# A change to a kernel

A Trainium2 kernel in raw Bass. Each change is traced through the code before it is run; then its result is given, and at the end why.

## The inputs

From the reference program:

~~~python
D_MODEL = 1024
BATCH = 1
SEQ = 512
DEPTH = 1
DEC_BATCH = 8
DEC_SEQ = 16
PAST_LEN = 512
CHUNK = 64
QBLOCK = 128
DA_HEADS = 4
DA_DV = D_MODEL // 2 // DA_HEADS
DA_DH = DA_DV // 2
DA_QK = DA_HEADS * 2 * DA_DH
DA_WIDTH = DA_HEADS * DA_DV
GDN_HEADS = 4
GDN_DV = D_MODEL // 2 // GDN_HEADS
GDN_DK = GDN_DV
GDN_WIDTH = GDN_HEADS * GDN_DV
GDN_QKV = GDN_HEADS * (2 * GDN_DK + GDN_DV)
CONV_W = 4
IN_COLS = 2 * DA_QK + DA_WIDTH + GDN_QKV + 2 * GDN_HEADS + GDN_WIDTH
MIX_WIDTH = DA_WIDTH + GDN_WIDTH
X_HEADS = 4
X_DH = D_MODEL // X_HEADS
N_MEM = 256
N_GROUPS = 4
E_PER_GROUP = 8
N_EXPERTS = N_GROUPS * E_PER_GROUP
TOP_K = 2
D_EXPERT = 256
NORM_EPS = 1e-6
NEG_INF = -1e30
kernel_name = 'hybrid_diffattn_gdn_hmoe_stream_step'
~~~

The reference program's inputs, by name, type and shape:

~~~text
x_prompt: float32 [1, 512, 1024]
x_sample: float32 [8, 16, 1024]
cache_diff_k: float32 [1, 8, 512, 4, 128]
cache_diff_v: float32 [1, 8, 512, 4, 128]
state_gdn_conv: float32 [1, 8, 3, 1536]
state_gdn: float32 [1, 8, 4, 128, 128]
cache_mem_k: float32 [1, 8, 256, 4, 256]
cache_mem_v: float32 [1, 8, 256, 4, 256]
mem_prompt: float32 [1, 256, 1024]
g_mix: float32 [1, 1024]
w_in: float32 [1, 1024, 3592]
lam_q1: float32 [1, 64]
lam_k1: float32 [1, 64]
lam_q2: float32 [1, 64]
lam_k2: float32 [1, 64]
g_subln: float32 [1, 128]
conv_w: float32 [1, 4, 1536]
a_log: float32 [1, 4]
dt_bias: float32 [1, 4]
g_gdn_out: float32 [1, 128]
w_out: float32 [1, 1024, 1024]
g_cross: float32 [1, 1024]
g_mem: float32 [1, 1024]
w_ck: float32 [1, 1024, 1024]
w_cv: float32 [1, 1024, 1024]
w_cq: float32 [1, 1024, 1024]
w_co: float32 [1, 1024, 1024]
g_ffn: float32 [1, 1024]
w_grp: float32 [1, 1024, 4]
b_grp: float32 [1, 4]
w_rt: float32 [1, 1024, 32]
b_rt: float32 [1, 32]
w_gate: float32 [1, 32, 1024, 256]
w_up: float32 [1, 32, 1024, 256]
w_down: float32 [1, 32, 256, 1024]
g_final: float32 [1024]
~~~

## The kernel

This version passes the check below. Parts that the changes do not touch are left out, as marked.

~~~python
from contextlib import ExitStack
import numpy as np
import concourse.bass as bass
from concourse import mybir
F32 = mybir.dt.float32
U32 = mybir.dt.uint32
ALU = mybir.AluOpType
ACT = mybir.ActivationFunctionType
AX = mybir.AxisListType
P = 128
D = 1024
KC = D // P
NT = 5
NTP = 4
SEQ = 512
NB = 8
TB = 16
PAST = 512
H = 4
MEM = 256
CONV = 4
# ... lines 22 to 29 left out
EPS = 1e-6
BIG = 1.0e30
LAM_INIT = 0.8 - 0.6
GW = 3 + SEQ + NB * (TB + 3)
GS = 3 + SEQ
def constant_columns():
    p = np.arange(P)[:, None]
    f = np.arange(P)[None, :]
# ... lines 38 to 43 stand in the diff
    cols["low_p"] = np.where(f < p, 0.0, -BIG)
    cols["low_s"] = np.where((f < p) & same, 0.0, -BIG)
    cols["up_p"] = np.where(f >= p, 0.0, -BIG)
    cols["up_s"] = np.where((f >= p) & same, 0.0, -BIG)
# ... lines 48 to 50 left out
    cols["stream_off"] = np.repeat(np.where(np.arange(NB)[:, None] == f // TB, 0.0, -BIG).reshape(1, -1), P, 0)
    cols["stream_row"] = (p // TB == np.arange(NB)[None, :]) * 1.0
    row = np.arange(P)
    h, m, q = row // 32, (row // 16) % 2, row % 16
    cols["pick"] = (h * 16 + q)[:, None] == np.arange(64)[None, :]
    cols["map0"] = (m == 0)[:, None]
    cols["map1"] = (m == 1)[:, None]
# ... lines 58 to 64 stand in the diff
    cols["iota32"] = np.repeat(np.arange(NE)[None] * 1.0, P, 0)
    cols["block"] = np.repeat(np.arange(BLKPAD + 1)[None] * 1.0, P, 0)
    cols["pair"] = p + P * np.arange(TOPK * NT)[None, :] + 1
    cols["slot0"] = np.repeat(CAP * np.arange(NBLK)[None] * 1.0, P, 0)
    cols["iota_cap"] = np.repeat(np.arange(CAP)[None] * 1.0, P, 0)
    slot = np.arange(CAP)[:, None] + CAP * np.arange(NBLK)[None]
# ... lines 71 to 78 left out
NCONST = _at
class Steps:
    def __init__(self, sem, name, names):
        self.groups = []
        self.of = {}
        for i, group in enumerate(names.split("|")):
            group = group.split()
            self.groups.append([sem(f"{name}{i or ''}"), len(group), 0])
# ... lines 87 to 89 left out
    def arm(self, eng):
        for sem, n, _ in self.groups:
            eng.sem_inc(sem, 2 * n)
    def __getitem__(self, name):
        return self.groups[self.of[name][0]][0]
    def after(self, it, name):
        i, k = self.of[name]
        n = self.groups[i][1]
        return it * n + (k + 1 + 2 * n)
    def step(self, name):
        i, k = self.of[name]
        group = self.groups[i]
        assert group[2] % group[1] == k, (name, k, group)
        group[2] += 1
        return group[0]
def weight_jobs():
# ... lines 106 to 111 left out
    mix = [("mix", t, n) for n in range(2) for t in range(NT)]
    memory = [("mk", t, n) for n in range(2) for t in range(2)] + [("mv", t, n) for n in range(2) for t in range(2)]
    return {"project": project, "mix": mix, "memory": memory, "cq": wide("cq", KC),
            "co": [("co", t, n) for n in range(2) for t in range(NTP)] + [("co", NTP, n) for n in range(2)]}
JOBS = weight_jobs()
ORDER = [job for group in ("project", "mix", "memory", "cq", "co") for job in JOBS[group]]
JOB_BANK = [n % (2 if job[0] in ("conv", "gz", "gab") else 4) for n, job in enumerate(ORDER)]
def bank_before(n):
    return max((m for m in range(n) if JOB_BANK[m] == JOB_BANK[n]), default=None)
# ... lines 121 to 129 stand in the diff
    ["dq", "dk", "dv", "conv0", "conv1", "conv2", "gz"] + [f"da{b}" for b in range(NB)]
    + ["mix0", "mix1", "mk0", "mk1", "mv0", "mv1", "cq0", "cq1"] + [f"x{b}" for b in range(NB)]
):
    UNIT[_u] = _n
WSLOT = 6 * D
def unit_of(job):
    what, a, b = job
    if what == "conv":
        return UNIT[f"conv{a // 4}"]
    if what in ("mix", "mk", "mv"):
# ... lines 140 to 142 left out
    return None if what in ("gab", "co") else UNIT[what]
# ... lines 144 to 149 left out
def build_encoder_step(nc, a):
    ctx = ExitStack()
    with ctx:
        def sb(name, shape, dt=F32):
            return ctx.enter_context(nc.sbuf_tensor("sb_" + name, shape, dt))
        def sem(name):
            return ctx.enter_context(nc.semaphore(name))
        def steps(name, names):
            return Steps(sem, name, names)
        const = sb("const", [P, NCONST])
        x_buf = sb("x", [P, NT * D])
        x = x_buf[:, :].rearrange("p (t d) -> p t d", t=NT)
        act_a = sb("act_a", [P, KC, NT * P])
        act_b = sb("act_b", [P, KC * NT * P])
        attn = sb("attn", [P, 3 * NT * 512])
        conv = sb("conv", [P, 12 * GW])
        gz = sb("gz", [P, NT, 512])
        W = sb("W", [P, 2, WSLOT])
        scr = sb("scr", [P, 3, D])
        small = sb("small", [P, 768])
        gains = sb("gains", [P, 4, KC])
# ... lines 171 to 173 left out
        def C(name, h=None):
            at, n = CONST_AT[name]
            v = const[:, at:at + n]
            return v if h is None else v.unsqueeze(1).to_broadcast([P, h, n])
        free = [0]
        def little(n):
            free[0] += n
            assert free[0] <= 768
            return small[:, free[0] - n:free[0]]
        ident = C("ident")
        dq = attn[:, 0:2560].rearrange("p (h t) -> p h t", h=H)
        dk = attn[:, 2560:5120].rearrange("p (h t) -> p h t", h=H)
        dv = attn[:, 5120:7680].rearrange("p (t c) -> p t c", t=NT)
        dk_tok = act_b[:, 0:2560].rearrange("p (t c) -> p t c", t=NT)
        cv = conv[:, :].rearrange("p (m c) -> p m c", m=12)
# ... lines 189 to 194 stand in the diff
        s_w = [sem(f"w_loaded{k}") for k in range(2)]
        s_kv = [sem(f"kv_loaded{k}") for k in range(2)]
        s_hist = sem("conv_history_loaded")
        s_job = sem("jobs_computed")
        s_taken = {"act": sem("jobs_taken_by_act"), "dve": sem("jobs_taken_by_dve")}
        s_out = sem("outputs_stored")
        n_out = [0]
        def taken(n):
            return s_taken[evacuator(n)]
        def taken_count(n):
            return TAKEN[evacuator(n)][n]
        def all_taken(eng, last):
            for e in ("act", "dve"):
                if TAKEN[e][last]:
# ... lines 209 to 265 stand in the diff
            return W[:, n % 2, 0:4096].rearrange("p (c n) -> p c n", c=KC)
        spare = [W[:, 0, 4096:], W[:, 1, 4096:]]
        s_co = [sem(f"w_co_loaded{n}") for n in range(2)]
        def co_chunk(n, c):
            return spare[c // 4][:, 512 * (c % 4):512 * (c % 4) + 512] if n == 0 else conv[:, 512 * c:512 * c + 512]
        def run_jobs(pe, names, src, between=None, only=None):
            at = -1
            for n, job in enumerate(ORDER):
                what, ja, jb = job
# ... lines 275 to 278 left out
                if what == "co" and ja == NTP:
                    pe.wait_ge(xs_act["o"], xs_act.after(NB - 1, "o"))
# ... lines 281 to 286 left out
                if m is not None:
                    pe.wait_ge(taken(m), taken_count(m))
# ... lines 289 to 312 left out
        def take_jobs(me, eng, names, dst, between=None, only=None):
            at = -1
            for n, job in enumerate(ORDER):
                if job[0] not in names or evacuator(n) != me or (only is not None and n not in only):
                    continue
                at += 1
                if between is not None:
                    between(at)
                eng.wait_ge(s_job, n + 1)
                for i, (o, b, scale) in enumerate(dst(job, bank[JOB_BANK[n]])):
                    if job[0] in ("mix", "co"):
                        ins = nc.vector.tensor_tensor(o, b, o, ALU.add)
                    elif me == "act":
                        ins = nc.scalar.mul(o, b, scale) if scale != 1.0 else nc.scalar.copy(o, b)
                    elif scale != 1.0:
                        ins = nc.vector.tensor_scalar(o, b, scale, None, ALU.mult)
                    else:
                        ins = nc.vector.tensor_copy(o, b)
                ins.then_inc(s_taken[me], 1)
        def project_dst(job, b):
            what, ja, jb = job
# ... lines 334 to 379 left out
        s_small = sem("small_loaded")
# ... lines 381 to 391 left out
        N_SMALL = 16 * (4 + 2 + 2 + CONV + 1)
# ... lines 393 to 395 left out
        def prep_dve_a(dve):
            p_dve.arm(dve)
            dve.wait_ge(s_small, N_SMALL)
            dve.wait_ge(s_const, 16)
            l4 = lam4.rearrange("p (a b c) -> p a b c", a=2, b=2)
            nc.vector.tensor_tensor(l4[:, :, 0, :], l4[:, :, 0, :], l4[:, :, 1, :], ALU.mult).then_inc(p_dve.step("lam0"), 1)
            dve.wait_ge(p_dve["lam0"], p_dve.after(0, "lam0"))
            nc.vector.tensor_reduce(lamp, l4[:, :, 0, :], AX.X, ALU.add).then_inc(p_dve.step("lam1"), 1)
            dve.wait_ge(p_act["lam"], p_act.after(0, "lam"))
            nc.vector.scalar_tensor_tensor(nlam, lame[:, 1:2], -LAM_INIT, lame[:, 0:1], ALU.add, ALU.subtract).then_inc(p_dve.step("nlam"), 1)
            dve.wait_ge(p_dve["nlam"], p_dve.after(0, "nlam"))
            nc.vector.tensor_tensor(row_sign, C("map1"), nlam, ALU.mult).then_inc(p_dve.step("sign"), 1)
            dve.wait_ge(p_dve["sign"], p_dve.after(0, "sign"))
            nc.vector.tensor_tensor(row_sign, row_sign, C("map0"), ALU.add).then_inc(p_dve.step("sign2"), 1)
            nc.vector.tensor_scalar(gdn_g[:, 0:128], gdn_g[:, 0:128], 1.0 - LAM_INIT, None, ALU.mult).then_inc(p_dve.step("gsub"), 1)
            dve.wait_ge(p_pe["hist"], p_pe.after(0, "hist"))
            for b in range(NB):
                ins = nc.vector.tensor_copy(cv[:, :, GS + 19 * b:GS + 19 * b + 3],
                                            bank[7][:, 0:288].rearrange("p (m r) -> p m r", m=12)[:, :, 3 * b:3 * b + 3])
            ins.then_inc(p_dve.step("hist"), 1)
# ... lines 416 to 419 left out
            nc.scalar.activation(nexp_a, alog, ACT.Exp).then_inc(p_act.step("ea"), 1)
        def prep_pe_a(pe):
# ... lines 422 to 427 stand in the diff
        def prep_pe_b(pe):
            for t in range(NT):
                pe.wait_ge(taken(ORDER.index(("dk", t, 0))), taken_count(ORDER.index(("dk", t, 0))))
                if t >= 2:
                    pe.wait_ge(p_dve[f"kT{t - 2}"], p_dve.after(0, f"kT{t - 2}"))
                else:
                    pe.wait_ge(n_dve["mix"][f"ev{NT - 1}b"], n_dve["mix"].after(0, f"ev{NT - 1}b"))
# ... lines 435 to 446 left out
        def turn_k_dve(dve):
            for t in range(NT):
                dve.wait_ge(p_pe[f"kT{t}"], p_pe.after(0, f"kT{t}"))
                nc.vector.tensor_copy(dk[:, :, t * P:(t + 1) * P], quarters(bank[4 + t % 2])).then_inc(p_dve.step(f"kT{t}"), 1)
# ... lines 451 to 607 left out
        def head_norm_dve(dve, s, s_act, s_pool, t, b, gain, osq, on, part=None):
            if part != 1:
                dve.wait_ge(s_act["sq"], s_act.after(t, "sq"))
                nc.vector.tensor_reduce(oss, h4(osq), AX.X, ALU.add).then_inc(s.step("ss"), 1)
# ... lines 612 to 618 left out
            nc.gpsimd.tensor_scalar(oss, oss, 1.0 / P, EPS, ALU.mult, ALU.add).then_inc(s.step("ms"), 1)
            pool.wait_ge(s["ms"], s.after(t, "ms"))
            nc.gpsimd.tensor_tensor(oss, oss, C("minus_half")[:, 0:4], ALU.pow).then_inc(s.step("rn"), 1)
        def da_act(act):
# ... lines 623 to 625 left out
            for u in range(UN + 2):
# ... lines 627 to 629 left out
                if u < UN:
# ... lines 631 to 633 left out
                    for m in range(2):
                        nc.scalar.activation(prob[q][:, m, 0:n], bank[2 + m][:, 0:n], ACT.Exp, bias=nmax[q][:, m:m + 1],
                                             accum_out=psum_p[q][:, m:m + 1]).then_inc(d_act.step(f"p{m}"), 1)
# ... lines 637 to 688 left out
        def streams_sync(sp, first_unit, ck, cvv, s_pe):
            def one(b, k):
# ... lines 691 to 695 left out
                def src(c):
                    v = c[0][b] if isinstance(b, int) else c[0][bass.ds(b, 1)].rearrange("o t h c -> (o t) h c")
                    return v.rearrange("(t p) h c -> p t (h c)", p=P)
# ... lines 699 to 745 left out
        def das_act_stage(act, b, stage):
# ... lines 747 to 749 left out
            elif stage == 4:
                act.wait_ge(das_dve["mxm"], das_dve.after(b, "mxm"))
                nc.scalar.activation(s_P[:, 0:512], bank[7][:, :], ACT.Exp, bias=s_mx[:, 0:1],
                                     accum_out=s_sum[:, 0:1]).then_inc(das_act.step("p"), 1)
                nc.scalar.activation(s_P[:, 512:640], s_sn, ACT.Exp, bias=s_mx[:, 0:1],
                                     accum_out=s_sum[:, 1:2]).then_inc(das_act.step("pn"), 1)
# ... lines 756 to 843 left out
        stage = attn[:, 0:1536].rearrange("p (m t) -> p m t", m=12)
# ... lines 845 to 980 left out
        def gdn_act_tile(act, t, sample, side):
            s, sp_, sd, spo = (gs_act, gs_pe, gs_dve, gs_pool) if sample else (g_act, g_pe, g_dve, g_pool)
            if sample:
                for i in range(3):
                    src = cv[:, 4 * i:4 * i + 4, GS:GW].rearrange("p m (b c) -> p m b c", b=NB)[:, :, :, 0:TB]
# ... lines 986 to 988 left out
                nc.scalar.copy(stage[:, :, :], cv[:, :, tile_cols(t)]).then_inc(s.step("stage"), 1)
# ... lines 990 to 1033 left out
            dst = act_a[:, 4:8, SEQ:] if sample else act_a[:, 4:8, tile_cols(t)]
# ... lines 1035 to 1047 left out
                    nc.gpsimd.tensor_tensor(rqk, rqk, C("minus_half"), ALU.pow).then_inc(s.step("rn"), 1)
# ... lines 1049 to 1052 left out
                    nc.gpsimd.tensor_tensor(goss, goss, C("minus_half")[:, 0:4], ALU.pow).then_inc(s.step("orn"), 1)
# ... lines 1054 to 1078 left out
            nc.vector.tensor_reduce(rqk, gsq2.rearrange("p (h c) -> p h c", h=8), AX.X, ALU.add).then_inc(s.step("ss"), 1)
# ... lines 1080 to 1156 left out
        def gdn_dve_states(dve):
# ... lines 1158 to 1163 left out
            for h in range(H):
# ... lines 1165 to 1174 left out
                tt(vM, over(vnew), C("stream_row").unsqueeze(2).to_broadcast([P, NB, P]), ALU.mult).then_inc(gh_dve.step("vM"), 1)
# ... lines 1176 to 1193 left out
        mem_rows = act_b[:, 2048:4096].rearrange("p (t d) -> p t d", t=2)
        mem_act = act_b[:, 0:2048].rearrange("p (c t) -> p c t", c=KC)
        mk_tok = conv[:, 0:2048].rearrange("p (t d) -> p t d", t=2)
        mkT = conv[:, 2048:4096].rearrange("p (c m) -> p c m", c=KC)
        mv = conv[:, 4096:6144].rearrange("p (t d) -> p t d", t=2)
        m_pe = steps("mem_pe", "t0 t1 t2 t3")
        m_dve = steps("mem_dve", "t0 t1 t2 t3")
        s_mem = sem("memory_rows_loaded")
        s_xback = sem("x_reloaded")
        def mem_turn_pe(pe):
# ... lines 1204 to 1210 stand in the diff
                    c, m = 2 * g + i // 2, i % 2
                    mm = nc.tensor.transpose(quarters(bank[4 + g % 2])[:, i, :], mk_tok[:, m, c * P:(c + 1) * P], ident)
# ... lines 1213 to 1226 left out
        def xp_pe(pe):
# ... lines 1228 to 1230 left out
            pe.wait_ge(n_dve["cross"][f"ev{NT - 1}b"], n_dve["cross"].after(0, f"ev{NT - 1}b"))
# ... lines 1232 to 1297 left out
        xs_act = steps("x_stream_act", "f0 f2 p pv o")
# ... lines 1299 to 1303 left out
        def xs_pe_stage(pe, b, k, stage):
            kk, vv = kv_slot(UNIT["x0"], k, True)
            if stage < 4:
                f = stage
                if f == 0:
                    pe.wait_ge(s_kv[k], (b - k) * 16 + 32 + 32 * (NB // 2))
                    pe.wait_ge(xs_act["o"], xs_act.after(b - 1, "o"))
                elif f % 2:
                    pe.wait_ge(xs_act[f"f{f - 1}"], xs_act.after(b, f"f{f - 1}"))
                else:
                    pe.wait_ge(xs_dve[f"f{f - 1}"], xs_dve.after(b, f"f{f - 1}"))
                for i in range(4):
                    src = kk[:, i % 2, (2 * f + i // 2) * P:(2 * f + i // 2 + 1) * P]
                    mm = nc.tensor.transpose(quarters(bank[6])[:, i, :], src, ident)
                mm.then_inc(xs_pe.step(f"f{f}"), 1)
            elif stage == 4:
                pe.wait_ge(xs_dve["f3"], xs_dve.after(b, "f3"))
                pe.wait_ge(xs_act["f2"], xs_act.after(b, "f2"))
                for c in range(2):
                    for h in range(H):
                        mm = nc.tensor.matmul(bank[7][32 * h:32 * h + 32, 0:MEM], c_q[:, 2 * h + c, :], c_KT[:, 2 * h + c, :],
                                              start=c == 0, stop=c == 1, skip_group_check=True)
                mm.then_inc(xs_pe.step("sc"), 1)
            elif stage == 5:
                pe.wait_ge(xs_dve["pn"], xs_dve.after(b, "pn"))
                for m in range(2):
                    mm = nc.tensor.transpose(bank[6][:, m * P:(m + 1) * P], c_P[:, m * P:(m + 1) * P], ident)
                mm.then_inc(xs_pe.step("pT"), 1)
            elif stage == 6:
                pe.wait_ge(xs_dve["pT"], xs_dve.after(b, "pT"))
                for m in range(2):
                    for h in range(H):
                        mm = nc.tensor.matmul(bank[7][32 * h:32 * h + 32, 0:MEM], c_aT[:, m * P + 32 * h:m * P + 32 * h + 32],
                                              vv[:, m, MEM * h:MEM * h + MEM], start=m == 0, stop=m == 1, skip_group_check=True)
                mm.then_inc(xs_pe.step("pv"), 1)
            else:
                pe.wait_ge(xs_act["pv"], xs_act.after(b, "pv"))
                for e in range(2):
                    mm = nc.tensor.transpose(bank[6][:, e * P:(e + 1) * P], c_o[:, e * P:(e + 1) * P], ident)
                mm.then_inc(xs_pe.step("oT"), 1)
        def xs_act_stage(act, b, stage):
            if stage in (0, 2):
                act.wait_ge(xs_pe[f"f{stage}"], xs_pe.after(b, f"f{stage}"))
                nc.scalar.copy(c_KT[:, 2 * stage:2 * stage + 2, :],
                               bank[6][:, :].rearrange("p (c m) -> p c m", c=2)).then_inc(xs_act.step(f"f{stage}"), 1)
            elif stage == 4:
                act.wait_ge(xs_dve["mx"], xs_dve.after(b, "mx"))
                nc.scalar.activation(c_P, bank[7][:, 0:MEM], ACT.Exp, bias=c_mx, accum_out=c_sum).then_inc(xs_act.step("p"), 1)
            elif stage == 6:
                act.wait_ge(xs_pe["pv"], xs_pe.after(b, "pv"))
                nc.scalar.copy(c_o, bank[7][:, 0:MEM]).then_inc(xs_act.step("pv"), 1)
            elif stage == 7:
                act.wait_ge(xs_pe["oT"], xs_pe.after(b, "oT"))
                src = bank[6][:, 0:2 * P].rearrange("p (e h t) -> p e h t", e=2, h=H)
                dst = act_a[:, :, SEQ + b * TB:SEQ + (b + 1) * TB].rearrange("p (h e) t -> p e h t", h=H)
                for e in range(2):
                    ins = nc.scalar.copy(dst[:, e, :, :], src[:, e, :, 0:TB])
                ins.then_inc(xs_act.step("o"), 1)
        def xs_dve_stage(dve, b, stage):
            if stage == 0:
                dve.wait_ge(xs_pe["sc"], xs_pe.after(b - 1, "sc"))
                nc.vector.tensor_copy(c_q[:, :, 0:TB], xq[:, :, SEQ + b * TB:SEQ + (b + 1) * TB]).then_inc(xs_dve.step("q"), 1)
            elif stage in (1, 3):
                dve.wait_ge(xs_pe[f"f{stage}"], xs_pe.after(b, f"f{stage}"))
                nc.vector.tensor_copy(c_KT[:, 2 * stage:2 * stage + 2, :],
                                      bank[6][:, :].rearrange("p (c m) -> p c m", c=2)).then_inc(xs_dve.step(f"f{stage}"), 1)
            elif stage == 4:
                dve.wait_ge(xs_pe["sc"], xs_pe.after(b, "sc"))
                nc.vector.tensor_reduce(c_mx, bank[7][:, 0:MEM], AX.X, ALU.max, negate=True).then_inc(xs_dve.step("mx"), 1)
            elif stage == 5:
                dve.wait_ge(xs_act["p"], xs_act.after(b, "p"))
                nc.vector.reciprocal(c_sum, c_sum).then_inc(xs_dve.step("r"), 1)
                dve.wait_ge(xs_dve["r"], xs_dve.after(b, "r"))
                nc.vector.tensor_scalar(c_P, c_P, c_sum, None, ALU.mult).then_inc(xs_dve.step("pn"), 1)
            elif stage == 6:
                dve.wait_ge(xs_pe["pT"], xs_pe.after(b, "pT"))
                nc.vector.tensor_copy(c_aT, bank[6][:, 0:MEM]).then_inc(xs_dve.step("pT"), 1)
        h_row = conv[:, 0:5 * D].rearrange("p (t d) -> p t d", t=NT)
        gffn_row = conv[:, 6144:7168]
        w_route = conv[:, 7168:7168 + 36 * KC].rearrange("p (c n) -> p c n", c=KC)
        b_route = conv[:, 7456:7492]
        at_r = [0]
        def rs(*shape):
            n = int(np.prod(shape))
# ... lines 1388 to 1424 left out
        s_rows = [sem(f"rows_stored{k}") for k in range(2)]
# ... lines 1426 to 1454 left out
        def route_dve(dve):
# ... lines 1456 to 1571 left out
            tt(in_block, in_block, C("pair").unsqueeze(2).to_broadcast([P, 2 * NT, NBLK]), ALU.mult).then_inc(r_dve.step("pairs"), 1)
# ... lines 1573 to 1577 left out
            tt(ov, ov, C("empty")[r_], ALU.mult).then_inc(r_dve.step("e1"), 1)
# ... lines 1579 to 1590 left out
            nc.vector.tensor_copy(token_all[r_, 0:NBLK], tf).then_inc(r_dve.step("token"), 1)
            dve.wait_ge(r_dve["token"], r_dve.after(0, "token"))
# ... lines 1593 to 1605 stand in the diff
        xgT = [act_b[:, 640 * i:640 * i + 640].rearrange("p (c s) -> p c s", c=KC) for i in range(2)]
# ... lines 1607 to 1612 left out
        s_ew = [sem(f"expert_loaded{k}") for k in range(2)]
        s_xg = [sem(f"tokens_gathered{k}") for k in range(2)]
        s_go = sem("indirect_dma_may_go")
# ... lines 1616 to 1684 left out
        def moe_act(act):
# ... lines 1686 to 1691 left out
            with act.Fori(0, n) as i:
                for k in range(2):
# ... lines 1694 to 1698 left out
                    act.wait_ge(s_rows[k], i * 16 + H_ROWS[k])
                    nc.scalar.copy(yb[k][0:CAP, 0:512], bank[4][0:CAP, :]).then_inc(e_act.step("y0"), 1)
        def moe_dve(dve):
# ... lines 1702 to 1713 left out
            with dve.Fori(0, n) as i:
                for k in range(2):
# ... lines 1716 to 1721 left out
                    dve.wait_ge(s_rows[k], i * 16 + H_ROWS[k])
# ... lines 1723 to 1726 left out
        back = [Wf[:, 1024 * i:1024 * i + 1024] for i in range(2 * NT)]
# ... lines 1728 to 1733 stand in the diff
        f_pool = steps("final_pool", "ms rn")
        s_store = [sem(f"y_stored{i}") for i in range(2)]
        def final_pool(pool):
            n = rounds(pool)
            for k in range(2):
                pool.wait_ge(s_rows[k], n * 16 + H_ROWS[k])
# ... lines 1740 to 1743 left out
            for i in range(2 * NT):
# ... lines 1745 to 1753 stand in the diff
                for k, w in ((0, w1), (1, w2)):
# ... lines 1755 to 1757 left out
            f2_dve.arm(dve)
            dve.wait_ge(f_pool["rn"], f_pool.after(0, "rn"))
            dve.wait_ge(s_gfin, 16)
# ... lines 1761 to 1774 stand in the diff
            sp.wait_ge(e_pe["d1"], e_pe.after(2 * n - 1, "d1"))
            sp.dma_start(gfin_row, a["g_final"].partition_broadcast(P)).then_inc(s_gfin, 16)
            for t in range(NT):
                sp.wait_ge(f2_dve["y"], f2_dve.after(t, "y"))
                dst = a["y_prompt"][0][t * P:(t + 1) * P, :] if t < NTP else a["y_sample"].rearrange("b t d -> (b t) d")
                sp.dma_start(dst, scr[:, t % 2, :]).then_inc(s_store[t % 2], 16)
            sp.wait_ge(s_store[0], 16 * 3)
            sp.wait_ge(s_store[1], 16 * 2)
        def store(eng, dst, src):
            n_out[0] += 16
            eng.dma_start(dst, src).then_inc(s_out, 16)
# ... lines 1786 to 1789 left out
        def rest_dst(job, b):
            what, ja, jb = job
            if what in ("mix", "co"):
                return [(x[:, ja, 512 * jb:512 * jb + 512], b[:, :], 1.0)]
            if what == "cq":
                n = 512 if jb == 0 else P
                return [(xq[:, ja, 512 * jb:512 * jb + n], b[:, 0:n], 1.0 / 16)]
# ... lines 1797 to 1803 stand in the diff
            for i, n in enumerate(("g_mix", "g_mem", "g_cross", "g_ffn")):
# ... lines 1805 to 1810 stand in the diff
            for i in range(3):
                load_weight(sp, f"conv{i}", w_in, cols(3 + i))
            load_weight(sp, "gz", w_in, slice(3080, 3592))
            for t in range(NT):
                for what, src, out in (("dk", dk_tok, "new_diff_k"), ("dv", dv, "new_diff_v")):
                    sp.wait_ge(taken(ORDER.index((what, t, 0))), taken_count(ORDER.index((what, t, 0))))
                    dst = (a[out + "_p"][0, 0].rearrange("t h c -> t (h c)")[t * P:(t + 1) * P] if t < NTP
# ... lines 1818 to 1825 left out
            sp.wait_ge(das_pe["sc"], das_pe.after(NB - 1, "sc"))
            for h in range(H):
                sp.dma_start(states[:, h, :, :], a["state_gdn"][0].rearrange("b h k v -> h k b v")[h]).then_inc(s_state, 16)
            sp.wait_ge(gs_act["mix"], gs_act.after(0, "mix"))
# ... lines 1830 to 1838 left out
            sp.dma_start(mem_rows[:, :, :], a["mem_prompt"][0].rearrange("(t p) d -> p t d", p=P)).then_inc(s_mem, 16)
# ... lines 1840 to 1842 left out
            sp.dma_start(gffn_row, a["g_ffn"][0].partition_broadcast(P)).then_inc(s_route, 16)
# ... lines 1844 to 1859 left out
            sp.dma_start(conv[:, 0:4096].rearrange("p (c n) -> p c n", n=512), w_co[:, :, cols(1)]).then_inc(s_co[1], 16)
            streams_sync(sp, UNIT["x0"], a["cache_mem_k"], a["cache_mem_v"], xs_pe)
            moe_sync(sp)
            final_sync(sp)
# ... lines 1864 to 1874 stand in the diff
            pe.wait_ge(o_act["mix"], o_act.after(NTP - 1, "mix"))
            pe.wait_ge(das_copy["v"], das_copy.after(0, "v"))
            gdn_pe_prompt(pe)
# ... lines 1878 to 1907 stand in the diff
            act.wait_ge(s_out, 16 * (2 * NT + 2))
            act.wait_ge(d_pe["pv"], d_pe.after(UN - 1, "pv"))
            act.wait_ge(o_pe["oT"], o_pe.after(NTP - 1, "oT"))
            act.wait_ge(das_copy["v"], das_copy.after(0, "v"))
# ... lines 1912 to 1939 stand in the diff
            prep_dve_b(dve)
# ... lines 1941 to 1944 left out
            gdn_dve(dve)
# ... lines 1946 to 1978 stand in the diff
SCRATCH = {"h_rows": ((NT * P, D), F32), "pair_rows": ((NPAIR + 2 * CAP, D), F32)}
OUTPUTS = [
    ("y_prompt", (1, SEQ, D)), ("y_sample", (NB, TB, D)),
# ... lines 1982 to 1996 left out
    for name, value in arrays.items():
# ... lines 1998 to 2005 left out
~~~

## The check

Each version is built for the chip and then run in the instruction-level simulator with its race detector on. The run must end, and the outputs must be finite and agree with the reference within bounds. A version can fail by a data race, a semaphore race, a deadlock, NaN or inf, wrong values, a read of memory that it has not written, or a refusal by the build. The simulator fills memory that was never written with NaN and refuses most reads of bytes that still belong to an earlier tile. The race detector takes semaphore waits and drains, with what follows from them, as order. Queue order serves between TensorE's matmuls and transposes, except in the row-tile case below; on another engine it does not order a compute instruction's write after an earlier compute instruction's read, whatever the distance. It also counts as data races, when nothing orders them, two engines on one PSUM bank and 32-partition quadrant, reads included; two matmuls from different row tiles of one tiling mode into one bank and quadrant; and two Pool instructions in which different Q7 cores both read or both write the same 16 partitions, the cores being counted from each operand's start partition. A wait on an engine's compute instruction covers its earlier compute instructions. Most reads of SBUF or PSUM bytes last written under another tensor's name are refused, padding included.

## Change 1, to the kernel above

~~~diff
--- before.py
+++ after.py
@@ -38,6 +38,7 @@
     same = p // TB == f // TB
     cols = {}
     cols["ident"] = (p == f) * 1.0
+    cols["minus_half"] = np.full((P, 8), -0.5)
     cols["ones"] = np.ones((P, P))
     cols["cum_p"] = (p <= f) * 1.0
     cols["cum_s"] = ((p <= f) & same) * 1.0
@@ -58,7 +59,6 @@
     cols["capacities"] = np.repeat(CAP * np.arange(NT * P // CAP)[None] * 1.0, P, 0)
     cols["minus_one"] = np.full((P, 1), -1.0)
     cols["eps"] = np.full((P, 1), EPS)
-    cols["minus_half"] = np.full((P, 8), -0.5)
     cols["qk_scale"] = np.repeat(np.array([[P] * 4 + [1.0] * 4]), P, 0)
     cols["iota8"] = np.repeat(np.arange(8.0)[None], P, 0)
     cols["group"] = np.repeat((np.arange(NE) // EPG)[None] * 1.0, P, 0)
@@ -121,9 +121,8 @@
 def evacuator(n):
     return "dve" if ORDER[n][0] in ("mix", "co") or n % 2 else "act"
 TAKEN = {e: np.cumsum([evacuator(n) == e for n in range(len(ORDER))]).tolist() for e in ("act", "dve")}
-FIRST_OF = {}
-for _n, _job in enumerate(ORDER):
-    FIRST_OF.setdefault(_job[0], _n)
+MEM_JOBS = [n for n, job in enumerate(ORDER) if job[0] in ("mk", "mv")]
+CO_JOBS = [n for n, job in enumerate(ORDER) if job[0] == "co"]
 LAST_OF = {job[0]: n for n, job in enumerate(ORDER)}
 UNIT = {}
 for _n, _u in enumerate(
@@ -189,6 +188,7 @@
         bank = [ctx.enter_context(nc.psum_tensor(f"bank{i}", [P, 512], F32)) for i in range(8)]
         def quarters(b):
             return b[:, :].rearrange("p (h c) -> p h c", h=4)
+        s_ident = sem("identity_loaded")
         s_const = sem("const_loaded")
         s_gain = sem("gains_loaded")
         s_x = [sem(f"x_loaded{t}") for t in range(NT)]
@@ -209,57 +209,72 @@
                     eng.wait_ge(s_taken[e], TAKEN[e][last])
         NORMS = {"mix": NT, "mem": 2, "cross": NT, "ffn": NT}
         n_act = {k: steps(f"norm_{k}_act", " ".join(f"sq{t}" for t in range(n))) for k, n in NORMS.items()}
-        n_pool = {k: steps(f"norm_{k}_pool", "ms rstd " + " ".join(f"g{t}" for t in range(n) if k == "ffn"))
-                  for k, n in NORMS.items()}
+        n_pool = {k: steps(f"norm_{k}_pool", " ".join(
+            f"ms{t} rn{t}" + (f" g{t - 1}" if k == "ffn" and t >= 1 else "") for t in range(n)) + (f" g{n - 1}" if k == "ffn" else ""))
+            for k, n in NORMS.items()}
         n_dve = {k: steps(f"norm_{k}_dve", " ".join(
             f"xn{t}" + ("" if t == 0 else f" ev{t - 1}a ev{t - 1}b") for t in range(n)) + f" ev{n - 1}a ev{n - 1}b")
             for k, n in NORMS.items()}
         n_pe = {k: steps(f"norm_{k}_pe", " ".join(f"tr{t}a tr{t}b" for t in range(n))) for k, n in NORMS.items()}
-        ss = little(8)
-        rstd = little(8)
-        def norm_act(act, k, src, ready):
+        ssq = {k: little(n) for k, n in NORMS.items()}
+        rstd = {k: little(n) for k, n in NORMS.items()}
+        def norm_act_tile(act, k, t, src, sem_, value):
             s = n_act[k]
-            s.arm(act)
-            for t in range(NORMS[k]):
-                act.wait_ge(*ready(t))
-                nc.scalar.activation(scr[:, 2, :], src(t), ACT.Square, accum_out=ss[:, t:t + 1]).then_inc(s.step(f"sq{t}"), 1)
-                act.wait_ge(s[f"sq{t}"], s.after(0, f"sq{t}"))
-        def norm_pool(pool, k):
-            s, n = n_pool[k], NORMS[k]
-            s.arm(pool)
-            pool.wait_ge(n_act[k][f"sq{n - 1}"], n_act[k].after(0, f"sq{n - 1}"))
-            nc.gpsimd.tensor_scalar(rstd[:, 0:n], ss[:, 0:n], 1.0 / D, EPS, ALU.mult, ALU.add).then_inc(s.step("ms"), 1)
-            pool.wait_ge(s["ms"], s.after(0, "ms"))
-            nc.gpsimd.tensor_tensor(rstd[:, 0:n], rstd[:, 0:n], C("minus_half")[:, 0:n], ALU.pow).then_inc(s.step("rstd"), 1)
+            if t == 0:
+                s.arm(act)
+            act.wait_ge(sem_, value)
+            if t:
+                act.wait_ge(s[f"sq{t - 1}"], s.after(0, f"sq{t - 1}"))
+            elif k == "cross":
+                act.wait_ge(n_act["mem"]["sq1"], n_act["mem"].after(0, "sq1"))
+            nc.scalar.activation(scr[:, 2, :], src, ACT.Square, accum_out=ssq[k][:, t:t + 1]).then_inc(s.step(f"sq{t}"), 1)
+        def norm_pool_tile(pool, k, t):
+            s = n_pool[k]
+            if t == 0:
+                s.arm(pool)
+            pool.wait_ge(n_act[k][f"sq{t}"], n_act[k].after(0, f"sq{t}"))
+            c = slice(t, t + 1)
+            nc.gpsimd.tensor_scalar(rstd[k][:, c], ssq[k][:, c], 1.0 / D, EPS, ALU.mult, ALU.add).then_inc(s.step(f"ms{t}"), 1)
+            pool.wait_ge(s[f"ms{t}"], s.after(0, f"ms{t}"))
+            nc.gpsimd.tensor_tensor(rstd[k][:, c], rstd[k][:, c], C("minus_half")[:, 0:1], ALU.pow).then_inc(s.step(f"rn{t}"), 1)
+        def norm_dve_rows(dve, k, t, src):
+            s = n_dve[k]
+            if t == 0:
+                s.arm(dve)
+            dve.wait_ge(n_pool[k][f"rn{t}"], n_pool[k].after(0, f"rn{t}"))
+            if t >= 2:
+                dve.wait_ge(n_pe[k][f"tr{t - 2}b"], n_pe[k].after(0, f"tr{t - 2}b"))
+                if k == "ffn":
+                    dve.wait_ge(n_pool[k][f"g{t - 2}"], n_pool[k].after(0, f"g{t - 2}"))
+            elif k == "cross":
+                dve.wait_ge(n_pe["mem"]["tr1b"], n_pe["mem"].after(0, "tr1b"))
+            nc.vector.tensor_scalar(scr[:, t % 2, :], src, rstd[k][:, t:t + 1], None, ALU.mult).then_inc(s.step(f"xn{t}"), 1)
+        def norm_dve_out(dve, k, t, gain, dst):
+            for i, ab in enumerate("ab"):
+                dve.wait_ge(n_pe[k][f"tr{t}{ab}"], n_pe[k].after(0, f"tr{t}{ab}"))
+                o = dst[:, 4 * i:4 * i + 4, t * P:(t + 1) * P]
+                g = gain[:, 4 * i:4 * i + 4].unsqueeze(2).to_broadcast([P, 4, P])
+                nc.vector.tensor_tensor(o, quarters(bank[4 + 2 * (t % 2) + i]), g, ALU.mult).then_inc(n_dve[k].step(f"ev{t}{ab}"), 1)
+        def norm_pe_tile(pe, k, t):
+            s = n_pe[k]
+            if t == 0:
+                s.arm(pe)
+            pe.wait_ge(n_dve[k][f"xn{t}"], n_dve[k].after(0, f"xn{t}"))
+            for i, ab in enumerate("ab"):
+                if t >= 2:
+                    pe.wait_ge(n_dve[k][f"ev{t - 2}{ab}"], n_dve[k].after(0, f"ev{t - 2}{ab}"))
+                elif k == "cross":
+                    pe.wait_ge(n_dve["mem"]["ev1b"], n_dve["mem"].after(0, "ev1b"))
+                for c in range(4):
+                    q = 4 * i + c
+                    mm = nc.tensor.transpose(quarters(bank[4 + 2 * (t % 2) + i])[:, c, :], scr[:, t % 2, q * P:(q + 1) * P], ident)
+                mm.then_inc(s.step(f"tr{t}{ab}"), 1)
         def norm_dve(dve, k, src, gain, dst):
-            s, n = n_dve[k], NORMS[k]
-            s.arm(dve)
-            dve.wait_ge(n_pool[k]["rstd"], n_pool[k].after(0, "rstd"))
-            for t in range(n + 1):
-                if t < n:
-                    if t >= 2:
-                        dve.wait_ge(n_pe[k][f"tr{t - 2}b"], n_pe[k].after(0, f"tr{t - 2}b"))
-                        if k == "ffn":
-                            dve.wait_ge(n_pool[k][f"g{t - 2}"], n_pool[k].after(0, f"g{t - 2}"))
-                    nc.vector.tensor_scalar(scr[:, t % 2, :], src(t), rstd[:, t:t + 1], None, ALU.mult).then_inc(s.step(f"xn{t}"), 1)
+            for t in range(NORMS[k] + 1):
+                if t < NORMS[k]:
+                    norm_dve_rows(dve, k, t, src(t))
                 if t >= 1:
-                    for i, ab in enumerate("ab"):
-                        dve.wait_ge(n_pe[k][f"tr{t - 1}{ab}"], n_pe[k].after(0, f"tr{t - 1}{ab}"))
-                        o = dst[:, 4 * i:4 * i + 4, (t - 1) * P:t * P]
-                        g = gain[:, 4 * i:4 * i + 4].unsqueeze(2).to_broadcast([P, 4, P])
-                        nc.vector.tensor_tensor(o, quarters(bank[4 + 2 * ((t - 1) % 2) + i]), g, ALU.mult).then_inc(s.step(f"ev{t - 1}{ab}"), 1)
-        def norm_pe(pe, k):
-            s = n_pe[k]
-            s.arm(pe)
-            for t in range(NORMS[k]):
-                pe.wait_ge(n_dve[k][f"xn{t}"], n_dve[k].after(0, f"xn{t}"))
-                for i, ab in enumerate("ab"):
-                    if t >= 2:
-                        pe.wait_ge(n_dve[k][f"ev{t - 2}{ab}"], n_dve[k].after(0, f"ev{t - 2}{ab}"))
-                    for c in range(4):
-                        q = 4 * i + c
-                        mm = nc.tensor.transpose(quarters(bank[4 + 2 * (t % 2) + i])[:, c, :], scr[:, t % 2, q * P:(q + 1) * P], ident)
-                    mm.then_inc(s.step(f"tr{t}{ab}"), 1)
+                    norm_dve_out(dve, k, t - 1, gain, dst)
         def x_tile(t):
             return x[:, t, :]
         def slot(n):
@@ -422,6 +437,7 @@
             p_pe.arm(pe)
             pe.wait_ge(s_const, 16)
             pe.wait_ge(s_hist, 16)
+            pe.wait_ge(n_dve["mix"][f"ev{NT - 1}b"], n_dve["mix"].after(0, f"ev{NT - 1}b"))
             for m in range(12):
                 mm = nc.tensor.transpose(bank[7][:, 24 * m:24 * m + 24], hist[:, m * P:(m + 1) * P], ident[0:24, 0:24])
             mm.then_inc(p_pe.step("hist"), 1)
@@ -1204,7 +1220,7 @@
             m_pe.arm(pe)
             all_taken(pe, LAST_OF["mk"])
             for g in range(4):
-                pe.wait_ge(n_dve["mem"]["ev1b"], n_dve["mem"].after(0, "ev1b"))
+                pe.wait_ge(n_dve["cross"][f"ev{NT - 1}b"], n_dve["cross"].after(0, f"ev{NT - 1}b"))
                 if g >= 2:
                     pe.wait_ge(m_dve[f"t{g - 2}"], m_dve.after(0, f"t{g - 2}"))
                 for i in range(4):
@@ -1593,13 +1609,15 @@
         def ffn_rows_pool(pool):
             s = n_pool["ffn"]
             pool.wait_ge(s_route, 64)
-            pool.wait_ge(xs_act["o"], xs_act.after(NB - 1, "o"))
-            for t in range(NT):
-                pool.wait_ge(n_dve["ffn"][f"xn{t}"], n_dve["ffn"].after(0, f"xn{t}"))
-                nc.gpsimd.tensor_tensor(h_row[:, t, :], scr[:, t % 2, :], gffn_row, ALU.mult).then_inc(s.step(f"g{t}"), 1)
-            for t in range(NT):
-                pool.wait_ge(s[f"g{t}"], s.after(0, f"g{t}"))
-                pool.dma_start(a["h_rows"][t * P:(t + 1) * P, :], h_row[:, t, :]).then_inc(s_rows[t % 2], 16)
+            for u in range(NT + 1):
+                if u < NT:
+                    norm_pool_tile(pool, "ffn", u)
+                if u >= 1:
+                    t = u - 1
+                    pool.wait_ge(n_dve["ffn"][f"xn{t}"], n_dve["ffn"].after(0, f"xn{t}"))
+                    nc.gpsimd.tensor_tensor(h_row[:, t, :], scr[:, t % 2, :], gffn_row, ALU.mult).then_inc(s.step(f"g{t}"), 1)
+                    pool.wait_ge(s[f"g{t}"], s.after(0, f"g{t}"))
+                    pool.dma_start(a["h_rows"][t * P:(t + 1) * P, :], h_row[:, t, :]).then_inc(s_rows[t % 2], 16)
             for k in range(2):
                 pool.wait_ge(s_rows[k], H_ROWS[k])
         xg = [act_a[:, :, :].rearrange("p c t -> p (c t)")[:, 1024 * i:1024 * i + 1024] for i in range(2)]
@@ -1728,6 +1746,7 @@
         gfin_row = Wf[:, 10240:11264]
         s_back = [sem(f"rows_back{i}") for i in range(2 * NT)]
         s_gfin = sem("g_final_loaded")
+        ss_f, rstd_f = little(NT), little(NT)
         f_dve = steps("final_dve", "x1 x2")
         f2_dve = steps("final_norm_dve", "xn y")
         f_act = steps("final_act", "sq")
@@ -1745,9 +1764,9 @@
                 pool.dma_start(back[i], a["pair_rows"][i * P:(i + 1) * P, :]).then_inc(s_back[i], 16)
             f_pool.arm(pool)
             pool.wait_ge(f_act["sq"], f_act.after(NT - 1, "sq"))
-            nc.gpsimd.tensor_scalar(rstd[:, 0:NT], ss[:, 0:NT], 1.0 / D, EPS, ALU.mult, ALU.add).then_inc(f_pool.step("ms"), 1)
+            nc.gpsimd.tensor_scalar(rstd_f[:, 0:NT], ss_f[:, 0:NT], 1.0 / D, EPS, ALU.mult, ALU.add).then_inc(f_pool.step("ms"), 1)
             pool.wait_ge(f_pool["ms"], f_pool.after(0, "ms"))
-            nc.gpsimd.tensor_tensor(rstd[:, 0:NT], rstd[:, 0:NT], C("minus_half")[:, 0:NT], ALU.pow).then_inc(f_pool.step("rn"), 1)
+            nc.gpsimd.tensor_tensor(rstd_f[:, 0:NT], rstd_f[:, 0:NT], C("minus_half")[:, 0:NT], ALU.pow).then_inc(f_pool.step("rn"), 1)
         def final_dve(dve):
             f_dve.arm(dve)
             for t in range(NT):
@@ -1761,14 +1780,14 @@
             for t in range(NT):
                 if t >= 2:
                     dve.wait_ge(s_store[t % 2], 16 * (t // 2))
-                nc.vector.tensor_scalar(scr[:, t % 2, :], x[:, t, :], rstd[:, t:t + 1], None, ALU.mult).then_inc(f2_dve.step("xn"), 1)
+                nc.vector.tensor_scalar(scr[:, t % 2, :], x[:, t, :], rstd_f[:, t:t + 1], None, ALU.mult).then_inc(f2_dve.step("xn"), 1)
                 dve.wait_ge(f2_dve["xn"], f2_dve.after(t, "xn"))
                 nc.vector.tensor_tensor(scr[:, t % 2, :], scr[:, t % 2, :], gfin_row, ALU.mult).then_inc(f2_dve.step("y"), 1)
         def final_act(act):
             f_act.arm(act)
             for t in range(NT):
                 act.wait_ge(f_dve["x2"], f_dve.after(t, "x2"))
-                nc.scalar.activation(scr[:, 2, :], x[:, t, :], ACT.Square, accum_out=ss[:, t:t + 1]).then_inc(f_act.step("sq"), 1)
+                nc.scalar.activation(scr[:, 2, :], x[:, t, :], ACT.Square, accum_out=ss_f[:, t:t + 1]).then_inc(f_act.step("sq"), 1)
                 act.wait_ge(f_act["sq"], f_act.after(t, "sq"))
         def final_sync(sp):
             n = rounds(sp)
@@ -1797,7 +1816,7 @@
             return [((mk_tok if what == "mk" else mv)[:, ja, 512 * jb:512 * jb + 512], b[:, :], 1.0)]
         @block.sync
         def _(sp):
-            sp.dma_start(const[:, :], a["const"]).then_inc(s_const, 16)
+            sp.dma_start(const[:, 0:P + 8], a["const"][:, 0:P + 8]).then_inc(s_ident, 16)
             for t in range(NTP):
                 sp.dma_start(x[:, t, :], a["x_prompt"][0][t * P:(t + 1) * P, :]).then_inc(s_x[t], 16)
             sp.dma_start(x[:, 4, :], a["x_sample"].rearrange("b t d -> (b t) d")).then_inc(s_x[4], 16)
@@ -1805,6 +1824,7 @@
                 sp.dma_start(gains[:, i, :], a[n][0].rearrange("(c p) -> p c", p=P), allow_slow_non_contiguous=True).then_inc(s_gain, 16)
             load_weight(sp, "dq", w_in, cols(0))
             load_weight(sp, "dk", w_in, cols(1))
+            sp.dma_start(const[:, P + 8:], a["const"][:, P + 8:]).then_inc(s_const, 16)
             sp.dma_start(hist, a["state_gdn_conv"][0].rearrange("b j c -> (b j) c")).then_inc(s_hist, 16)
             prep_sync_load(sp)
             load_weight(sp, "dv", w_in, cols(2))
@@ -1864,11 +1884,13 @@
             sp.wait_ge(s_out, n_out[0])
         @block.tensor
         def _(pe):
+            pe.wait_ge(s_ident, 16)
+            for t in range(NT):
+                norm_pe_tile(pe, "mix", t)
+            pe.wait_ge(n_dve["mix"][f"ev{NT - 1}b"], n_dve["mix"].after(0, f"ev{NT - 1}b"))
+            run_jobs(pe, ("dq", "dk", "dv"), act_a)
+            pe.wait_ge(s_small, N_SMALL)
             prep_pe_a(pe)
-            norm_pe(pe, "mix")
-            pe.wait_ge(n_dve["mix"][f"ev{NT - 1}b"], n_dve["mix"].after(0, f"ev{NT - 1}b"))
-            pe.wait_ge(s_small, N_SMALL)
-            run_jobs(pe, ("dq", "dk", "dv"), act_a)
             prep_pe_b(pe)
             da_pe(pe)
             tails_pe(pe)
@@ -1878,30 +1900,35 @@
             gdn_pe_sample(pe)
             pe.wait_ge(gs_act["mix"], gs_act.after(0, "mix"))
             run_jobs(pe, ("mix",), act_a)
-            norm_pe(pe, "mem")
+            for t in range(2):
+                norm_pe_tile(pe, "mem", t)
             pe.wait_ge(n_dve["mem"]["ev1b"], n_dve["mem"].after(0, "ev1b"))
-            run_jobs(pe, ("mk", "mv"), mem_act)
+            for i in range(len(MEM_JOBS)):
+                run_jobs(pe, ("mk", "mv"), mem_act, None, MEM_JOBS[i:i + 1])
+                if i < NT:
+                    norm_pe_tile(pe, "cross", i)
             mem_turn_pe(pe)
-            norm_pe(pe, "cross")
             pe.wait_ge(n_dve["cross"][f"ev{NT - 1}b"], n_dve["cross"].after(0, f"ev{NT - 1}b"))
             run_jobs(pe, ("cq",), act_a)
             xp_pe(pe)
             pe.wait_ge(x_act["o0"], x_act.after(NTP - 1, "o0"))
             pe.wait_ge(x_dve["o1"], x_dve.after(NTP - 1, "o1"))
             xs_pe.arm(pe)
-            def stream(job, c):
-                if job < NB:
-                    xs_pe_stage(pe, job, job % 2, c)
-            run_jobs(pe, ("co",), act_a, stream)
-            norm_pe(pe, "ffn")
+            for i, n in enumerate(CO_JOBS):
+                between = (lambda job, c: xs_pe_stage(pe, i, i % 2, c)) if i < NB else None
+                run_jobs(pe, ("co",), act_a, between, [n])
+                if i >= NB:
+                    for t in range(2 * (i - NB), 2 * (i - NB) + 2):
+                        norm_pe_tile(pe, "ffn", t)
+            norm_pe_tile(pe, "ffn", NT - 1)
             route_pe(pe)
             moe_pe(pe)
         @block.scalar
         def _(act):
+            for t in range(NT):
+                norm_act_tile(act, "mix", t, x_tile(t), s_x[t], 16)
+            take_jobs("act", act, ("dq", "dk", "dv"), project_dst)
             prep_act_a(act)
-            act.wait_ge(s_const, 16)
-            norm_act(act, "mix", x_tile, lambda t: (s_x[t], 16))
-            take_jobs("act", act, ("dq", "dk", "dv"), project_dst)
             act.wait_ge(n_dve["mix"][f"xn{NT - 1}"], n_dve["mix"].after(0, f"xn{NT - 1}"))
             da_act(act)
             prep_act_b(act)
@@ -1912,28 +1939,35 @@
             gate_act(act)
             act.wait_ge(c_act["gz"], c_act.after(0, "gz"))
             gdn_act(act)
-            norm_act(act, "mem", lambda t: mem_rows[:, t, :], lambda t: (s_mem, 16))
+            for t in range(2):
+                norm_act_tile(act, "mem", t, mem_rows[:, t, :], s_mem, 16)
+            def x_sum(what, t):
+                return ORDER.index((what, t, 1))
+            for t in range(NT):
+                n = x_sum("mix", t)
+                norm_act_tile(act, "cross", t, x_tile(t), taken(n), taken_count(n))
             take_jobs("act", act, ("mk", "mv"), rest_dst)
-            def x_sum(what, t):
-                n = ORDER.index((what, t, 1))
-                return taken(n), taken_count(n)
-            norm_act(act, "cross", x_tile, lambda t: x_sum("mix", t))
             take_jobs("act", act, ("cq",), rest_dst)
             xp_act(act)
             xs_act.arm(act)
             for b in range(NB):
                 for stage in range(STAGES):
                     xs_act_stage(act, b, stage)
-            norm_act(act, "ffn", x_tile, lambda t: x_sum("co", t))
+                if b >= 5:
+                    n = x_sum("co", b - 5)
+                    norm_act_tile(act, "ffn", b - 5, x_tile(b - 5), taken(n), taken_count(n))
+            for t in (3, 4):
+                n = x_sum("co", t)
+                norm_act_tile(act, "ffn", t, x_tile(t), taken(n), taken_count(n))
             route_act(act)
             moe_act(act)
             final_act(act)
         @block.vector
         def _(dve):
-            prep_dve_a(dve)
             dve.wait_ge(s_gain, 64)
             norm_dve(dve, "mix", x_tile, gains[:, 0, :], act_a)
             take_jobs("dve", dve, ("dq", "dk", "dv"), project_dst)
+            prep_dve_a(dve)
             turn_k_dve(dve)
             da_dve(dve)
             das_start(dve)
@@ -1946,33 +1980,48 @@
             dve.wait_ge(s_xback, 16 * NT)
             take_jobs("dve", dve, ("mix",), rest_dst)
             norm_dve(dve, "mem", lambda t: mem_rows[:, t, :], gains[:, 1, :], mem_act)
-            take_jobs("dve", dve, ("mk", "mv"), rest_dst)
+            norm_dve_rows(dve, "cross", 0, x_tile(0))
+            for i in range(len(MEM_JOBS)):
+                if i + 1 < NT:
+                    norm_dve_rows(dve, "cross", i + 1, x_tile(i + 1))
+                take_jobs("dve", dve, ("mk", "mv"), rest_dst, None, MEM_JOBS[i:i + 1])
+                if i < NT:
+                    norm_dve_out(dve, "cross", i, gains[:, 2, :], act_a)
             mem_turn_dve(dve)
-            norm_dve(dve, "cross", x_tile, gains[:, 2, :], act_a)
             take_jobs("dve", dve, ("cq",), rest_dst)
             xp_dve(dve)
             xs_dve.arm(dve)
             xs_zero.arm(dve)
             nc.vector.memset(c_q, 0.0).then_inc(xs_zero.step("q"), 1)
             dve.wait_ge(xs_zero["q"], xs_zero.after(0, "q"))
-            def stream(job):
-                if job < NB:
+            for i, n in enumerate(CO_JOBS):
+                if i < NB:
                     for stage in range(STAGES):
-                        xs_dve_stage(dve, job, stage)
-            take_jobs("dve", dve, ("co",), rest_dst, stream)
-            norm_dve(dve, "ffn", x_tile, gains[:, 3, :], act_a)
+                        xs_dve_stage(dve, i, stage)
+                take_jobs("dve", dve, ("co",), rest_dst, None, [n])
+                if i == NB - 1:
+                    for t in range(2):
+                        norm_dve_rows(dve, "ffn", t, x_tile(t))
+                if i >= NB:
+                    for t in range(2 * (i - NB), 2 * (i - NB) + 2):
+                        norm_dve_out(dve, "ffn", t, gains[:, 3, :], act_a)
+                        if t + 2 < NT:
+                            norm_dve_rows(dve, "ffn", t + 2, x_tile(t + 2))
+            norm_dve_out(dve, "ffn", NT - 1, gains[:, 3, :], act_a)
             route_dve(dve)
             moe_dve(dve)
             final_dve(dve)
         @block.gpsimd
         def _(pool):
             prep_pool_a(pool)
-            norm_pool(pool, "mix")
+            pool.wait_ge(s_ident, 16)
+            for t in range(NT):
+                norm_pool_tile(pool, "mix", t)
             da_pool(pool)
             gdn_pool(pool)
-            norm_pool(pool, "mem")
-            norm_pool(pool, "cross")
-            norm_pool(pool, "ffn")
+            for k in ("mem", "cross"):
+                for t in range(NORMS[k]):
+                    norm_pool_tile(pool, k, t)
             ffn_rows_pool(pool)
             moe_pool(pool)
             final_pool(pool)
~~~

### Trace

1. Hunks in order.
 - Constants: `minus_half` moves to columns 128..135, right after `ident`.
 - `FIRST_OF` goes; `MEM_JOBS` and `CO_JOBS` arrive, with semaphore `s_ident`.
 - Norms are split per tile. `ssq` and `rstd` become one buffer per norm; `n_pool` gets `ms{t} rn{t}` and, for ffn, `g{t}`. They touch `scr` and banks 4..7.
 - `prep_pe_a` waits for mix `ev4b` before writing bank 7. `mem_turn_pe` waits for cross `ev4b`.
 - `ffn_rows_pool` makes statistics and gain rows per tile and drops the wait on `xs_act["o"]`. It writes `h_row` in `conv`.
 - Final norm: new `ss_f`, `rstd_f`.
 - Sync: the constant load is cut in two.
 - PE, ACT, DVE and Pool bodies: prep moves behind dq/dk/dv; cross norm is interleaved with mk/mv; ffn norm with the last co jobs.

2. Constants. `const[:, 0:P + 8]` covers `ident` (0..127) and `minus_half` (128..135), as both are the first entries of `cols`. PE and Pool each run `wait_ge(s_ident, 16)` before their first use. The rest arrives on `s_const`, which PE waits for in `prep_pe_a` and DVE in `prep_dve_a`. ACT lost its direct wait; the body of `prep_act_a` is only partly printed, so its own ordering is not traced further.

3. `little` grows from 16 columns to 2 × (5+2+5+5) + 10 = 44, so by 28. The assert's total cannot be formed from the printed lines. All slices are fp32 SBUF and legal for Pool.

4. Step names. For ffn the join gives ms0 rn0 ms1 rn1 g0 ms2 rn2 g1 ms3 rn3 g2 ms4 rn4 g3 g4. The Pool loop gives u=0: ms0 rn0; u=1: ms1 rn1 g0; u=4: ms4 rn4 g3; u=5: g4. The assert in `step` holds. DVE must issue xn0, xn1, ev0, xn2, ev1, xn3, ev2, xn4, ev3, ev4. Cross: rows 0, then i=0: rows 1, out 0; i=3: rows 4, out 3; i=4: out 4. This matches. Ffn: i=7: xn0 xn1; i=8: ev0 xn2 ev1 xn3; i=9: ev2 xn4 ev3; then ev4. This matches too.

5. Prologue. Does the moved history transpose collide on bank 7? Mix tiles 1 and 3 use bank 7, and the new `ev4b` wait covers DVE's reads of both. Jobs dq/dk/dv stay in banks 0..3. After the history copy, `prep_pe_b` waits for `kT0`, which DVE issues after `prep_dve_a`, so later bank 7 users on PE follow the copy. Where `hist` lives is left out.

6. Cross with mk/mv: can it lock? PE runs job 0, tile 0, job 1, tile 1, and so on. DVE issues xn0 and xn1, takes job 0, does ev0, then xn2, which needs `tr0b`. PE reaches tr0 after job 0, needing only xn0 and mem `ev1b`. At i=3, xn4 needs `tr2b`, behind job 2 and xn2, both earlier. ACT does all cross squares before taking mk/mv, and these need only taken mix jobs. No cycle. The first two rows of `scr` are guarded by mem `tr1b`, and `act_a` is free because DVE has already waited for every mix job.

7. Co with ffn: can it lock? `CO_JOBS` has ten entries. i=0..3 is (t,0), i=4..7 is (t,1), i=8 is (4,0), i=9 is (4,1). ACT after b=5 waits for job i=4, which DVE takes before its b=5 stages. At i=7, DVE's xn0 and xn1 need rn0 and rn1, which Pool produces at u=0 and u=1 before g0. At i=8, PE computes job 8, then tr0 and tr1; DVE takes job 8, then ev0, then xn2 (needs g0 and tr0b). No cycle appears.

8. Are banks and `act_a` safe there? PE's job 8 has `ja == NTP` and waits for `xs_act.after(NB - 1, "o")`, so banks 6 and 7 are free before tile 1. DVE's ev0 writes columns 0..127 of `act_a`; the remaining jobs 8 and 9 are for tile 4, columns 512 and up. ev4 comes after taking job 9. This closes. Whether the stream's `c_` buffers share `scr` is left out.

9. Pool's write into `conv`. The lines are `h_row = conv[:, 0:5 * D]` and
`nc.gpsimd.tensor_tensor(h_row[:, t, :], scr[:, t % 2, :], gffn_row, ALU.mult)`.
For t=0 the write covers columns 0..1023, for t=1 columns 1024..2047. Who else holds those columns? `co_chunk` for n=1 returns `conv[:, 512 * c:512 * c + 512]`, c=0..7, so columns 0..4095. Sync fills them by `sp.dma_start(conv[:, 0:4096]..., w_co[:, :, cols(1)]).then_inc(s_co[1], 16)`. They are the second-half co weights, so job i=9, ("co", 4, 1), needs them.

10. What holds g0 back from job 9? Pool's waits before g0:
 - `s_route` at 64, which signals loads, not matmuls;
 - ffn `sq0` and `sq1`, from ACT after b=5 and b=6, behind co jobs 4 and 5 being taken;
 - its own ms0 and, through program order, u=1;
 - `n_dve["ffn"]["xn0"]`.
In the old DVE body xn0 followed `take_jobs(dve, ("co",), ...)`, so it implied `s_job` past job 9. Now it is issued under `if i == NB - 1`, i=7, after taking CO_JOBS[7] = ("co", 3, 1). It implies job 7 only.

11. Could job 9 still be earlier through PE? PE's order is job 7, job 8, tiles 0 and 1, job 9. Tiles 0 and 1 wait for xn0 and xn1. So job 9's matmuls are issued only after xn1, and Pool's g0 needs only xn0 and rn1. Nothing makes g0 wait for job 9, and nothing makes job 9 wait for g0: job 9's printed waits are its bank's earlier `taken` and `xs_act["o"]`. By the Trainium skill's architecture page, engines run in parallel and synchronize only through semaphores, and unsynced access to the same memory is a real hazard. PE's reads of `conv[:, 0:1024]` and Pool's write of the same columns are therefore unordered.

12. Does the same hold for later rows? g1 (columns 1024..2047) waits for xn1 and rn2, where sq2 needs only job 6; g2 (2048..3071) waits for xn2, issued after job 8 is taken; neither implies job 9. g3 (3072..4095) comes after rn4, whose sq4 waits for job 9 taken, so g3 is ordered. Three of the four overlapping rows race. If a write lands first, x for the sample tile's second half is also wrong, but the race exists on any timing.

13. Final norm. `ss_f` and `rstd_f` have one writer chain each, sq to Pool to DVE, with the waits kept. This closes.

14. Weighing. Up to the co jobs the printed waits close, and no cycle was found. The unordered pair of steps 9 to 11 is present on every schedule: Pool's `h_row` rows 0 to 2 over the co weights that job ("co", 4, 1) still reads. Wrong values would be only its consequence. The forecast is a data race reported in the co/ffn stretch.

Verdict before the run: it fails with a data race (chance of passing: 4 in 100).

### Result

The version failed with a data race.

~~~text
RaceCondition: Single-core race (core 0)
READ(sb_conv) without proper synchronization with prior op WRITE(sb_conv) which is Pool instruction #115, but this READ is only synchronized with Pool instructions through #114.
Prior Instruction I-5648 :  PL TensorTensor wait:S[norm_ffn_dve]>=31 out=[dt.float32@sb_conv_set:[[8004, 128], [1, 1024]]] in=[dt.float32@sb_scr_set:[[3072, 128], [1, 1024]], dt.float32@sb_conv_set+6144:[[8004, 128], [1, 1024]]] op=AluOpType.mult  update:S[norm_ffn_pool]++1
Current Instruction I-2815 :  PE Matmult wait:S[jobs_taken_by_dve]>=52 out=[dt.float32@bank3_set:[[512, 128], [1, 512]]] in=[dt.float32@sb_conv_set:[[8004, 128], [1, 512]], dt.float32@sb_act_a_set+512:[[5120, 128], [1, 128]]] start_tensor_calc=True stop_tensor_calc=False tile_size=(128, 128) tile_position=(0, 0) 
~~~

## Trying a fix

Steps 9 to 11 found this fault: Pool #115 writes `sb_conv` columns 0..1023 (g0) after `norm_ffn_dve` 31, while PE's `start_tensor_calc` matmul of job ("co", 4, 1) reads columns 0..511. Pool must wait for that job, but only after rn1, since PE reaches it through xn0 and xn1.

~~~diff
--- before.py
+++ after.py
@@ -1615,4 +1615,5 @@
                 if u >= 1:
                     t = u - 1
+                    pool.wait_ge(s_job, LAST_OF["co"] + 1)
                     pool.wait_ge(n_dve["ffn"][f"xn{t}"], n_dve["ffn"].after(0, f"xn{t}"))
                     nc.gpsimd.tensor_tensor(h_row[:, t, :], scr[:, t % 2, :], gffn_row, ALU.mult).then_inc(s.step(f"g{t}"), 1)
~~~

The wait puts every `h_row` write after all co matmuls; job 8 also waits for the last stream `o`, which restores the dropped order. No cycle follows: job 9 needs tr0 and tr1, hence rn0 and rn1, all before g0; xn2 then follows g0, and sq4 follows the taking of job 9. The main risk is a second race in left-out route, stream or expert lines that the first one hid. Chance of passing: 82 in 100.

The patched version passed the check.

The run confirms that the wait on `s_job` orders the `h_row` writes after the co weight reads without a lock; no second fault showed. It was not run on a chip. The patch cures the fault. Rows g0 to g2 no longer overlap job ("co", 4, 1), and xn2 and xn3, which wait for g0 and g1, follow its matmuls too. For g3 and g4 the wait adds nothing, since rn4 already follows that job.

## Why change 1 failed

A conflicting access by two engines needs a semaphore order. The Trainium skill's architecture page says that engines synchronize only through semaphores and that unsynced access to the same memory is a real hazard. Before the change xn0 followed the whole DVE `take_jobs` of co, so Pool's wait for it implied that the weights had been read. A chip could therefore multiply by gain rows instead of weights; not run.

The trace in hindsight. Steps 9 to 11 decided it. Step 1 lists Pool among the bodies whose prep moves behind dq/dk/dv; `prep_pool_a(pool)` stays first in the Pool body, and nothing later in the trace rests on this. Step 6 says of ACT's cross squares that "these need only taken mix jobs"; false, since tile 0 also waits for mem `sq1` and each later tile for the previous square, all earlier on ACT, so no cycle follows. Step 6 also says that DVE "takes job 0"; job ("co", 4, 1) uses `bank3`, so its number is odd, and ten co jobs, eight memory jobs and an even number of cq jobs (their list is left out) make `MEM_JOBS[0]` even, so `evacuator` gives it to ACT and DVE skips it. ACT takes it after its cross squares, so still no cycle follows. Step 11 says "Pool's g0 needs only xn0 and rn1"; `s_route` at 64 is also waited for, as step 10 lists, and it does not order job 9. Step 12 says "sq2 needs only job 6"; it also waits for `sq1` and stands after ACT's b=7 stages, none of which follows job 9. Step 2's claim about Pool's first use rests on the unprinted body of `prep_pool_a`, and its ACT constants on `prep_act_a`. Steps 3, 5 and 8 left open the `little` total, the place of `hist` and the `c_` buffers. The patched version keeps those parts unchanged, so the check accepts them.

To carry over. When a producer step is moved ahead of the last jobs of a phase, list every wait on that step and check whether a consumer was relying on it to prove that the phase's reads of a reused buffer had finished.
